# Two-layer trunk of pooled-convolution and spatial-gating mixers with gated convolutional feed-forward blocks

A Trainium2 kernel in Tile, and a series of changes to it. Each change is traced through the code, then its result is given.

The kernel keeps the residual transposed in eight `h` tiles, until `ffn1` turns it into `y`, and runs `mixer0`, `ffn0`, `mixer1` and `ffn1` in turn, each with its own SBUF pool beside the lasting pools `cp`, `wp` and `tp`. Every large product is made of three F32R matmuls over high and low parts (`mm3`, or the same three written out in `seven`), with weights loaded into `raw` and split into `whi` and `wlo` by ScalarE and VectorE, or by an accumulating DMA in `summed`. From the third pair of hidden tiles on, the feed-forward blocks compute the up projection by a seven-product scheme in `seven`, while the gate projection stays direct. Matmuls write seven rotating `mm` banks and one `aux` bank, which VectorE and ScalarE evacuate. All semaphores are generated from the recorded reads and writes, and a tile whose tag has no free slot waits until an earlier tile of that tag is released.

## The inputs

The reference program's inputs, by name, type and shape:

~~~text
x: float32 [1, 512, 1024]
norm_mix: float32 [2, 1024]
norm_ffn: float32 [2, 1024]
final_norm: float32 [1024]
w_in_even: float32 [1, 1024, 2048]
conv_a: float32 [1, 3, 512]
w_pool: float32 [1, 4, 128, 128]
pool_scale: float32 [1, 512]
w_out_even: float32 [1, 1024, 1024]
w_in_odd: float32 [1, 1024, 2048]
sgu_norm: float32 [1, 1024]
w_spatial: float32 [1, 8, 128, 128]
b_spatial: float32 [1, 8, 128]
w_out_odd: float32 [1, 1024, 1024]
w_ffn_gate: float32 [2, 1024, 2816]
w_ffn_up: float32 [2, 1024, 2816]
conv_ffn: float32 [2, 3, 2816]
b_conv_ffn: float32 [2, 2816]
w_ffn_down: float32 [2, 2816, 1024]
~~~

## The kernel

This version passes the check below.

~~~python
from contextlib import ExitStack
import concourse.bass as bass
import concourse.tile as tile
from concourse import mybir
from concourse._compat import with_exitstack
from concourse.masks import make_identity
F32 = mybir.dt.float32
F32R = mybir.dt.float32r
BF16 = mybir.dt.bfloat16
AF = mybir.ActivationFunctionType
ALU = mybir.AluOpType
PSUM = bass.MemoryType.PSUM
P = 128
D = 1024
S = 512
NK = D // P
NT = S // P
FF = 2816
NF = FF // P
EPS = 1e-6
WINDOWS = (2, 4, 8, 16)
PAD = 16
WARM = 8
LINE = 64
@with_exitstack
def tile_trunk(ctx: ExitStack, tc: tile.TileContext, x, norm_mix, norm_ffn, final_norm,
               w_in_even, conv_a, w_pool, pool_scale, w_out_even, w_in_odd, sgu_norm,
               w_spatial, b_spatial, w_out_odd, w_ffn_gate, w_ffn_up, conv_ffn,
               b_conv_ffn, w_ffn_down, out):
    nc = tc.nc
    x = x[0]
    out = out[0]
    cp = ctx.enter_context(tc.tile_pool(name="cp", bufs=1))
    wp = ctx.enter_context(tc.tile_pool(name="wp", bufs=1))
    tp = ctx.enter_context(tc.tile_pool(name="tp", bufs=2))
    ps_mm = ctx.enter_context(tc.tile_pool(name="ps_mm", bufs=7, space=PSUM))
    ps_aux = ctx.enter_context(tc.tile_pool(name="ps_aux", bufs=1, space=PSUM))
    def mm_bank(name):
        return ps_mm.tile([P, 512], F32, tag="mm", name=name)
    def aux_bank(name):
        return ps_aux.tile([P, 512], F32, tag="aux", name=name)
    idle = tp.tile([P, 512], BF16, tag="rstd", name="idle")
    nc.vector.memset(idle, 0.0)
    clock = aux_bank("clock")
    for i in range(WARM):
        nc.tensor.matmul(clock, idle[:, :P], idle, start=i == 0, stop=i == WARM - 1)
    ident = cp.tile([P, P], F32, name="ident")
    make_identity(nc, ident)
    small = cp.tile([P, LINE], F32, name="small")
    ones = small[:, :1]
    nc.gpsimd.memset(ones, 1.0)
    def params0():
        return params("0", [
            ("ca", conv_rows(conv_a[0]), 12), ("psc", rows_of(pool_scale[0]), 4),
            ("ffn", rows_of(norm_ffn[0]), NK), ("cf", conv_rows(conv_ffn[0]), 3 * NF),
            ("bf", rows_of(b_conv_ffn[0]), NF)])
    def params1():
        return params("1", [
            ("mix", rows_of(norm_mix[1]), NK), ("bsp", b_spatial[0], NK),
            ("ffn", rows_of(norm_ffn[1]), NK), ("cf", conv_rows(conv_ffn[1]), 3 * NF),
            ("bf", rows_of(b_conv_ffn[1]), NF)])
    inorder = tc.keep_in_program_order
    eps = small[:, 1:2]
    nc.gpsimd.memset(eps, EPS)
    inv_pos = small[:, PAD : 2 * PAD]
    for t in range(PAD):
        nc.gpsimd.memset(inv_pos[:, t : t + 1], 1.0 / (t + 1))
    def params(layer, rows_, queue=nc.sync):
        rows = sum(n for _, _, n in rows_)
        pk = cp.tile([P, P], F32, tag="pk", bufs=1, name=f"pk{layer}")
        at, views = 0, {}
        for key, ap, n in rows_:
            queue.dma_start(pk[at : at + n, :], ap)
            views[key] = at
            at += n
        ps = aux_bank(f"prm_ps{layer}")
        nc.tensor.transpose(ps[:, :rows], pk[:rows, :], ident[:rows, :rows])
        sb = cp.tile([P, P], F32, tag="prm0" if layer == "0" else "prm1", name=f"prm{layer}")
        nc.vector.tensor_copy(sb[:, :rows], ps[:, :rows])
        def col(key, i):
            return sb[:, views[key] + i : views[key] + i + 1]
        return col
    def rows_of(ap):
        return ap.rearrange("(r p) -> r p", p=P)
    def conv_rows(ap):
        return ap.rearrange("w (r p) -> (w r) p", p=P)
    def fetch(src, a, b, name):
        raw = wp.tile([P, a, b], F32, tag="raw", bufs=4, name=f"raw_{name}")
        nc.sync.dma_start(raw, src)
        return raw, a, b, name
    def weights(src, a, b, name):
        return parts(*fetch(src, a, b, name))
    def summed(raw, a, b, name):
        hi = wp.tile([P, a, b], F32R, tag="whi", bufs=6, name=f"whi_{name}")
        lo = wp.tile([P, a, b], F32R, tag="wlo", bufs=6, name=f"wlo_{name}")
        nc.scalar.activation(lo, raw, AF.Copy, scale=-1.0)
        nc.gpsimd.dma_start(lo, raw, accum_op=ALU.add)
        nc.scalar.activation(hi, raw, AF.Copy)
        return hi, lo
    def parts(raw, a, b, name):
        hi = wp.tile([P, a, b], F32R, tag="whi", bufs=6, name=f"whi_{name}")
        lo = wp.tile([P, a, b], F32R, tag="wlo", bufs=6, name=f"wlo_{name}")
        nc.scalar.activation(hi, raw, AF.Copy)
        nc.vector.tensor_tensor(lo, raw, hi.bitcast(F32), ALU.subtract)
        return hi, lo
    def mm3(ps, lhs, rhs, start, stop):
        nc.tensor.matmul(ps, lhs[0], rhs[0], start=start, stop=False)
        nc.tensor.matmul(ps, lhs[0], rhs[1], start=False, stop=False)
        nc.tensor.matmul(ps, lhs[1], rhs[0], start=False, stop=stop)
    def group(name, outs, ks, lhs, rhs, tail, on_done, before=None, at_end=None):
        banks = {}
        head = max(0, len(ks) - tail)
        order = [(i, j) for i in range(head) for j in outs]
        order += [(i, j) for j in outs for i in range(head, len(ks))]
        at = -1
        for i, j in order:
            if i > at and before is not None:
                before(ks[i])
            at = max(at, i)
            if j not in banks:
                banks[j] = mm_bank(f"{name}_{j}")
            mm3(banks[j], lhs(ks[i], j), rhs(ks[i], j), i == 0, i == len(ks) - 1)
            if i == len(ks) - 1 and at_end is None:
                on_done(j, banks[j])
        if at_end is not None:
            at_end()
            for j in outs:
                on_done(j, banks[j])
    h = [cp.tile([P, S], F32, tag=f"h{k}", name=f"h{k}") for k in range(NK)]
    hg = [(cp.tile([P, S], F32R, name=f"hgh{k}"), cp.tile([P, S], F32R, name=f"hgl{k}"))
          for k in range(NK)]
    def hg_k(k):
        return hg[k][0], hg[k][1]
    class Norm:
        def __init__(self, name, gain, apart=False):
            self.name, self.gain, self.n, self.apart = name, gain, 0, apart
            self.ssq = tp.tile([P, S], F32, tag="ssq", bufs=1, name=f"ssq_{name}")
        def add(self, k):
            g = self.gain(k)
            nc.scalar.activation(hg[k][0], h[k], AF.Copy, scale=g)
            nc.vector.scalar_tensor_tensor(hg[k][1], h[k], g, hg[k][0].bitcast(F32),
                                           op0=ALU.mult, op1=ALU.subtract)
            self.square(k)
        def square(self, k, order=lambda ins: ins):
            if self.n == 0:
                order(nc.scalar.activation(self.ssq, h[k], AF.Square))
            elif self.n == NK - 1 and self.apart:
                self.last = tp.tile([P, S], F32, tag="rstd", name=f"last_{self.name}")
                order(nc.scalar.activation(self.last, h[k], AF.Square))
            else:
                sq = tp.tile([P, S], F32, tag="sq", name=f"sq_{self.name}{k}")
                order(nc.scalar.activation(sq, h[k], AF.Square))
                nc.gpsimd.tensor_tensor(self.ssq, self.ssq, sq, ALU.add)
            self.n += 1
        def rstd_tokens(self):
            ps = aux_bank(f"sst_{self.name}")
            for t in range(NT):
                ts_ = slice(t * P, (t + 1) * P)
                nc.tensor.matmul(ps[:, t : t + 1], self.ssq[:, ts_], ones, start=True, stop=False)
                nc.tensor.matmul(ps[:, t : t + 1], self.last[:, ts_], ones, start=False, stop=True)
            self.cols = inv_sqrt_cols(ps[:, :NT], NT, f"{self.name}t")
        def rstd_spread(self):
            ps = aux_bank(f"ssr_{self.name}")
            for t in range(NT):
                nc.tensor.transpose(ps[:, t * P : (t + 1) * P],
                                    self.cols[:, t : t + 1].to_broadcast([P, P]), ident)
            r = tp.tile([P, S], F32, tag="rstd", name=f"rstd_{self.name}")
            nc.scalar.copy(r, ps)
            return r
        def rstd_cols(self):
            ps = aux_bank(f"ssc_{self.name}")
            for t in range(NT):
                nc.tensor.matmul(ps[:, t : t + 1], self.ssq[:, t * P : (t + 1) * P],
                                 ones, start=True, stop=True)
            return inv_sqrt_cols(ps[:, :NT], NT, f"{self.name}c")
    def work(key, n, name):
        if n == S:
            return tp.tile([P, S], F32, tag="sq", name=f"{key}_{name}")
        return tp.tile([P, LINE], F32, tag=key, bufs=1, name=f"{key}_{name}")[:, :n]
    def newton(ms, n, name, r):
        sd = work("sd", n, name)
        nc.scalar.activation(sd, ms, AF.Sqrt)
        nc.vector.reciprocal(r, sd)
        nc.vector.tensor_tensor(ms, ms, r, ALU.mult)
        nc.vector.scalar_tensor_tensor(ms, ms, -0.5, r, op0=ALU.mult, op1=ALU.mult)
    def inv_sqrt(r, ss, n, name):
        ms = work("ms", n, name)
        nc.vector.tensor_scalar(ms, ss, 1.0 / D, EPS, op0=ALU.mult, op1=ALU.add)
        newton(ms, n, name, r)
        nc.vector.scalar_tensor_tensor(r, ms, 1.5, r, op0=ALU.add, op1=ALU.mult)
    def inv_sqrt_cols(ss, n, name):
        r = tp.tile([P, LINE], F32, tag="rc", name=f"rc_{name}")[:, :n]
        inv_sqrt(r, ss, n, name)
        return r
    def split(pool, src, name, scale=1.0, tag="a", bufs=None):
        hi = pool.tile([P, S], F32R, tag=f"{tag}hi", bufs=bufs, name=f"{name}_hi")
        lo = pool.tile([P, S], F32R, tag=f"{tag}lo", bufs=bufs, name=f"{name}_lo")
        nc.scalar.activation(hi, src, AF.Copy, scale=scale)
        if isinstance(scale, float):
            nc.vector.tensor_tensor(lo, src, hi.bitcast(F32), ALU.subtract)
        else:
            nc.vector.scalar_tensor_tensor(lo, src, scale, hi.bitcast(F32),
                                           op0=ALU.mult, op1=ALU.subtract)
        return hi, lo
    def conv3(dst, src, w0, w1, w2):
        nc.vector.tensor_scalar_mul(dst, src[:, 0:S], w0)
        nc.vector.scalar_tensor_tensor(dst, src[:, 1 : S + 1], w1, dst, op0=ALU.mult, op1=ALU.add)
        nc.vector.scalar_tensor_tensor(dst, src[:, 2 : S + 2], w2, dst, op0=ALU.mult, op1=ALU.add)
    NPADDED = 3
    ROW = S + PAD
    rows3 = cp.tile([P, NPADDED * ROW + PAD], F32, name="rows3")
    padded = [rows3[:, i * ROW : i * ROW + S + 2] for i in range(NPADDED)]
    for t in padded:
        nc.gpsimd.memset(t[:, 0:2], 0.0)
    turn = [0]
    def padded_tile():
        turn[0] += 1
        return padded[turn[0] % NPADDED]
    def project(name, w, acts, ks, norm, before=None):
        for gi in range(2):
            c0 = gi * 512
            chunks = {}
            for i in range(0, len(ks), 2):
                k0 = min(ks[i], ks[i + 1])
                hi, lo = weights(
                    w[k0 * P : (k0 + 2) * P, c0 : c0 + 512].rearrange("(k p) c -> p k c", p=P),
                    2, 512, f"{name}_{gi}_{k0}")
                chunks[k0], chunks[k0 + 1] = (hi, lo, 0), (hi, lo, 1)
            def lhs(k, j):
                hi, lo, n = chunks[k]
                cs = slice(j * P, (j + 1) * P)
                return hi[:, n, cs], lo[:, n, cs]
            def done(j, ps):
                k = gi * 4 + j
                nc.vector.tensor_tensor(h[k], ps, h[k], ALU.add)
                if norm is not None:
                    norm.add(k)
            group(f"{name}{gi}", range(4), ks, lhs, lambda k, j: acts[k], 4, done,
                  before if gi == 0 else None)
    prm0 = prm1 = None
    def in_fetch(name, w, c0, k, n):
        return fetch(w[k * P : (k + n) * P, c0 : c0 + 512].rearrange("(k p) c -> p k c", p=P),
                     n, 512, f"{name}_{k}")
    def in_parts(chunks, k, raw):
        hi, lo = parts(*raw)
        for i in range(raw[1]):
            chunks[k + i] = hi[:, i, :], lo[:, i, :]
    def in_group(name, w, c0, lhs_is_weight, on_done, tail, chunks=None, before=None):
        if chunks is None:
            chunks = {}
            for k in range(0, NK, 2):
                in_parts(chunks, k, in_fetch(name, w, c0, k, 2))
        def wt(k, j):
            cs = slice(j * P, (j + 1) * P)
            return chunks[k][0][:, cs], chunks[k][1][:, cs]
        def wt_wide(k, j):
            return chunks[k]
        def tokens(k, j):
            cs = slice(j * P, (j + 1) * P)
            return hg[k][0][:, cs], hg[k][1][:, cs]
        if lhs_is_weight:
            group(name, range(4), list(range(NK)), wt, lambda k, j: hg_k(k), tail, on_done, before)
        else:
            group(name, range(4), list(range(NK)), tokens, wt_wide, tail, on_done, before)
    def mixer0():
        nonlocal prm0
        w = w_in_even[0]
        with tc.tile_pool(name="m0", bufs=1) as mp:
            prm_mix = params("mix", [("mix", rows_of(norm_mix[0]), NK)], nc.scalar)
            norm = Norm("m0", lambda k: prm_mix("mix", k), apart=True)
            zchunks = {}
            xt = {}
            def load(k, n):
                t = mp.tile([P, NT, n * P], F32, tag="four", bufs=5, name=f"xt{k}")
                nc.sync.dma_start(
                    t, x[:, k * P : (k + n) * P].rearrange("(t p) d -> p t d", p=P))
                for i in range(n):
                    xt[k + i] = t[:, :, i * P : (i + 1) * P]
                raws[k] = in_fetch("z", w, 1536, k, n)
            raws = {}
            for k, n in ((0, 1), (1, 1), (2, 2), (4, 2)):
                load(k, n)
            def turn(k):
                ps = mm_bank(f"xt_ps{k}")
                for t in range(NT):
                    nc.tensor.transpose(ps[:, t * P : (t + 1) * P], xt[k][:, t, :], ident)
                if k in raws:
                    raw, a, b, name = raws.pop(k)
                    hi = wp.tile([P, a, b], F32R, tag="whi", bufs=6, name=f"whi_{name}")
                    lo = wp.tile([P, a, b], F32R, tag="wlo", bufs=6, name=f"wlo_{name}")
                    for i in range(a):
                        zchunks[k + i] = hi[:, i, :], lo[:, i, :], raw[:, i, :]
                whi, wlo, wraw = zchunks[k]
                inorder(nc.scalar.activation(whi, wraw, AF.Copy))
                inorder(nc.vector.tensor_copy(h[k], ps))
                g = prm_mix("mix", k)
                inorder(nc.scalar.activation(hg[k][0], h[k], AF.Copy, scale=g))
                inorder(nc.vector.tensor_tensor(wlo, wraw, whi.bitcast(F32), ALU.subtract))
                inorder(nc.vector.scalar_tensor_tensor(
                    hg[k][1], h[k], g, hg[k][0].bitcast(F32), op0=ALU.mult, op1=ALU.subtract))
                norm.square(k, inorder)
                if k == 0:
                    load(6, 2)
            def ahead(k):
                for i in (0, 1) if k == 0 else (k + 1,):
                    if i < NK:
                        turn(i)
            W = S + PAD
            mix = {}
            pooled = {}
            rstd = [None]
            zs = {}
            def z_copy(g, ps):
                zs[g] = mp.tile([P, S + LINE], F32, tag="z", bufs=2, name=f"z{g}")[:, :W]
                nc.gpsimd.memset(zs[g][:, :PAD], 0.0)
                nc.scalar.copy(zs[g][:, PAD:], ps)
            def z_done(g, ps):
                if g == 0:
                    norm.rstd_tokens()
                elif g == 2:
                    rstd[0] = norm.rstd_spread()
                    z_pool(0)
                    z_pool(1)
                z_copy(g, ps)
                if g > 1:
                    z_pool(g)
            def z_pool(g):
                win, z = WINDOWS[g], zs[g]
                nc.vector.tensor_tensor(z[:, PAD:], z[:, PAD:], rstd[0], ALU.mult)
                s, step = z, 1
                while step < win:
                    s2 = mp.tile([P, S + LINE], F32, tag="zs", bufs=3, name=f"zs{g}_{step}")[:, :W]
                    lo_c = 2 * step - 1
                    nc.vector.tensor_tensor(s2[:, lo_c:], s[:, lo_c:], s[:, lo_c - step : W - step],
                                            ALU.add)
                    s, step = s2, 2 * step
                pl = mp.tile([P, S], F32, tag="pl", bufs=2, name=f"pl{g}")
                nc.vector.scalar_tensor_tensor(pl, s[:, PAD:], 1.0 / win, z[:, PAD:],
                                               op0=ALU.mult, op1=ALU.subtract)
                e = win - 1
                nc.vector.tensor_tensor(pl[:, :e], s[:, PAD : PAD + e], inv_pos[:, :e], ALU.mult)
                nc.vector.tensor_tensor(pl[:, :e], pl[:, :e], z[:, PAD : PAD + e], ALU.subtract)
                pooled[g] = split(mp, pl, f"pl{g}", tag="mix", bufs=8)
            in_group("z", w, 1536, True, z_done, 2, zchunks, ahead)
            prm0 = params0()
            wpl = mp.tile([P, 4, P], F32, name="wpl")
            nc.sync.dma_start(wpl, w_pool[0].rearrange("g c d -> c g d"))
            wpl_hi = mp.tile([P, 4, P], F32R, name="wpl_hi")
            wpl_lo = mp.tile([P, 4, P], F32R, name="wpl_lo")
            nc.scalar.activation(wpl_hi, wpl, AF.Copy)
            nc.vector.tensor_tensor(wpl_lo, wpl, wpl_hi.bitcast(F32), ALU.subtract)
            ac = {}
            def c_done(j, ps):
                if j % 2 == 0:
                    ac["pair"] = mp.tile([P, 2, S], F32, tag="four", bufs=5, name=f"ac{j}")
                t = ac["pair"][:, j % 2, :]
                nc.vector.tensor_tensor(t, ps, rstd[0], ALU.mult)
                nc.gpsimd.tensor_tensor(t, t, rstd[0], ALU.mult)
                ac[j] = t
            in_group("ac", w, 512, True, c_done, 4)
            cv = {}
            def v_done(j, ps):
                p = padded_tile()
                nc.vector.tensor_tensor(p[:, 2:], ps, ac[j], ALU.mult)
                if j % 2 == 0:
                    cv["pair"] = mp.tile([P, 2, S], F32, tag="four", bufs=5, name=f"cv{j}")
                t = cv["pair"][:, j % 2, :]
                conv3(t, p, *(prm0("ca", 4 * i + j) for i in range(3)))
                nc.gpsimd.tensor_tensor(t, t, rstd[0], ALU.mult)
                cv[j] = t
            in_group("av", w, 1024, True, v_done, 4)
            for g in range(4):
                ps = mm_bank(f"pm{g}")
                mm3(ps, (wpl_hi[:, g, :], wpl_lo[:, g, :]), pooled[g], True, True)
                mix[4 + g] = split(mp, ps, f"yb{g}", scale=prm0("psc", g), tag="mix", bufs=8)
            def b_done(j, ps):
                nc.vector.tensor_tensor(cv[j], ps, cv[j], ALU.mult)
                mix[j] = split(mp, cv[j], f"ya{j}", tag="mix", bufs=8)
            in_group("ab", w, 0, True, b_done, 4)
            nxt = Norm("f0", lambda k: prm0("ffn", k), apart=True)
            project("oe", w_out_even[0], mix, [4, 5, 6, 7, 0, 1, 2, 3], nxt)
            return nxt
    PARTS = ((0, 2), (2, 6), (6, 10), (10, 14), (14, 18), (18, 22))
    HALF = S // 2
    NP = NK // 2
    PAIRS = [k for i in range(NP) for k in (i, i + NP)]
    def ffn_weights(layer, f, order):
        cs = slice(f * P, (f + 2) * P)
        return {(key, half): fetch(
            (w_ffn_gate if key == "g" else w_ffn_up)[layer][half * 512 : (half + 1) * 512, cs]
            .rearrange("(k p) c -> p k c", p=P), 4, 256, f"{key}{layer}_{f}_{half}")
            for key, half in order}
    class Ffn:
        def __init__(self, layer, prm, norm, ap, sums):
            self.layer, self.prm, self.ap, self.acts = layer, prm, ap, {}
            self.norm, self.sums = norm, sums
            self.t23, self.t41 = {}, {}
        def conv(self, t, ft):
            ap, prm, n = self.ap, self.prm, f"{self.layer}_{ft}"
            c = ap.tile([P, S], F32, tag="c", bufs=2, name=f"c{n}")
            nc.scalar.activation(c, t[:, 0:S], AF.Copy, scale=prm("cf", ft))
            for i in (1, 2):
                nc.vector.scalar_tensor_tensor(c, t[:, i : S + i], prm("cf", i * NF + ft), c,
                                               op0=ALU.mult, op1=ALU.add)
            return c
        def silu(self, c, ft):
            s = self.ap.tile([P, S], F32, tag="s", bufs=3, name=f"s{self.layer}_{ft}")
            nc.scalar.activation(s, c, AF.Silu, bias=self.prm("bf", ft))
            return s
        def act(self, ft, s):
            self.acts[ft] = split(self.ap, s, f"a{self.layer}_{ft}", tag="a", bufs=4)
        def pair_weights(self, f, order, by_dma=""):
            ch = {}
            for key, half in order:
                name = f"{key}{self.layer}_{f}_{half}"
                raw = wp.tile([P, 4, 2 * P], F32, tag="raw", bufs=4, name=f"raw_{name}")
                w = (w_ffn_gate if key == "g" else w_ffn_up)[self.layer][:, f * P : (f + 2) * P]
                w = w.rearrange("(h k p) c -> p h k c", h=2, p=P)
                for h_ in range(2):
                    nc.sync.dma_start(raw.rearrange("p (k h) c -> p h k c", h=2)[:, h_],
                                      w[:, h_, 2 * half : 2 * half + 2])
                ch[key, half] = (summed if key in by_dma else parts)(raw, 4, 2 * P, name)
            return ch
        def direct(self, f, normed, sets, ch, before=lambda i, j: None):
            layer = self.layer
            banks = {}
            for js in sets:
                for i, k in enumerate(PAIRS):
                    for j in js:
                        before(i, j)
                        hi, lo = ch["gu"[j // 2], i // 4]
                        c = slice((j % 2) * P, (j % 2 + 1) * P)
                        if j not in banks:
                            banks[j] = mm_bank(f"gu{layer}_{f}_{j}")
                        mm3(banks[j], (hi[:, i % 4, c], lo[:, i % 4, c]), hg_k(k),
                            i == 0, i == NK - 1)
            def evacuate():
                r = self.r
                gates = []
                for j in range(2):
                    t = padded_tile()
                    if normed:
                        nc.scalar.copy(t[:, 2:], banks[j])
                    else:
                        nc.vector.tensor_tensor(t[:, 2:], banks[j], r, ALU.mult)
                    s = self.silu(self.conv(t, f + j), f + j)
                    if not normed:
                        nc.gpsimd.tensor_tensor(s, s, r, ALU.mult)
                    gates.append(s)
                for j, s in enumerate(gates):
                    nc.vector.tensor_tensor(s, banks[2 + j], s, ALU.mult)
                    self.act(f + j, s)
            return evacuate
        def normalize(self, kp):
            n, r = f"{self.layer}_{kp}", self.r
            x = self.ap.tile([P, 2, S], F32, tag="sum", bufs=3, name=f"x{n}")
            for i, k in enumerate((kp, kp + NP)):
                nc.vector.scalar_tensor_tensor(x[:, i, :], h[k], self.prm("ffn", k), r,
                                               op0=ALU.mult, op1=ALU.mult)
            def halves(dst, src):
                nc.scalar.activation(dst[0], src, AF.Copy)
                nc.vector.tensor_tensor(dst[1], src, dst[0].bitcast(F32), ALU.subtract)
            halves(hg[kp], x[:, 0, :])
            halves(hg[kp + NP], x[:, 1, :])
            b11, b12 = x[:, 0, :HALF], x[:, 0, HALF:]
            b21, b22 = x[:, 1, :HALF], x[:, 1, HALF:]
            t = self.ap.tile([P, 4, HALF], F32, tag="sum", bufs=3, name=f"t{n}")
            nc.vector.tensor_tensor(t[:, 1, :], b22, b12, ALU.subtract)
            nc.vector.tensor_tensor(t[:, 0, :], t[:, 1, :], b11, ALU.add)
            nc.vector.tensor_tensor(t[:, 3, :], b12, b11, ALU.subtract)
            nc.vector.tensor_tensor(t[:, 2, :], b21, t[:, 0, :], ALU.subtract)
            self.t23[kp] = self.sums(kp)
            t41 = self.ap.tile([P, 2, 2, HALF], F32R, name=f"t41_{n}")
            self.t41[kp] = t41[:, 0], t41[:, 1]
            for (hi, lo), src in ((self.t23[kp], t[:, :2, :]), (self.t41[kp], t[:, 2:, :])):
                if kp < 2:
                    halves((hi, lo), src)
                    continue
                nc.scalar.activation(lo, src, AF.Copy, scale=-1.0)
                nc.gpsimd.dma_start(lo, src, accum_op=ALU.add)
                nc.scalar.activation(hi, src, AF.Copy)
        def moving(self, product, kp):
            if product in (1, 2, 3):
                k = kp if product == 1 else kp + NP
                c = slice(HALF, S) if product == 3 else slice(0, HALF)
                return hg[k][0][:, c], hg[k][1][:, c]
            if product in (6, 7):
                return tuple(t[:, product - 6, :] for t in self.t23[kp])
            return tuple(t[:, {4: 0, 5: 1}[product], :] for t in self.t41[kp])
        def seven(self, f):
            layer, ap, n = self.layer, self.ap, f"{self.layer}_{f}"
            raws = ffn_weights(layer, f, [(key, half) for key in "ug" for half in range(2)])
            r0, r1 = raws["u", 0][0], raws["u", 1][0]
            stat = {}
            def pair(name):
                return [wp.tile([P, 2, 4, P], F32R, tag=f"w{x}", bufs=6, name=f"w{x}_{name}_{n}")
                        for x in ("hi", "lo")]
            def halves(hi, lo, src):
                nc.scalar.activation(hi, src, AF.Copy)
                nc.vector.tensor_tensor(lo, src, hi.bitcast(F32), ALU.subtract)
            def put(product, hi_lo, i):
                stat[product] = hi_lo[0][:, i], hi_lo[1][:, i]
            w = pair("a11")
            halves(w[0][:, 0], w[1][:, 0], r0[:, :, :P])
            put(1, w, 0)
            gate = [parts(*raws["g", 0])]
            s23 = ap.tile([P, 2, 4, P], F32, tag="sum", bufs=3, name=f"s23_{n}")
            s14 = ap.tile([P, 2, 4, P], F32, tag="sum", bufs=3, name=f"s14_{n}")
            nc.vector.tensor_tensor(s14[:, 0], r0[:, :, P:], r1[:, :, P:], ALU.add)
            nc.vector.tensor_tensor(s23[:, 0], s14[:, 0], r0[:, :, :P], ALU.subtract)
            nc.vector.tensor_tensor(s23[:, 1], r0[:, :, :P], r0[:, :, P:], ALU.subtract)
            w = pair("s23")
            halves(*w, s23)
            put(6, w, 0)
            put(7, w, 1)
            gate.append(parts(*raws["g", 1]))
            nc.vector.tensor_tensor(s14[:, 1], r1[:, :, :P], s23[:, 0], ALU.subtract)
            w = pair("s14")
            halves(*w, s14)
            put(5, w, 0)
            put(3, w, 1)
            hi, lo = summed(*raws["u", 1])
            for i, product in enumerate((2, 4)):
                c = slice(i * P, (i + 1) * P)
                stat[product] = hi[:, :, c], lo[:, :, c]
            BANK = {1: "a", 6: "a", 7: "a", 4: "a", 5: "e", 3: "e", 2: "b"}
            banks, opened = {}, set()
            def multiply(product):
                at = BANK[product]
                if at not in banks:
                    banks[at] = mm_bank(f"u{at}{n}")
                ps = banks[at][:, :HALF]
                hi, lo = stat[product]
                for kp in range(NP):
                    b_hi, b_lo = self.moving(product, kp)
                    a_hi, a_lo = hi[:, kp, :], lo[:, kp, :]
                    for l, r, end in ((a_hi, b_hi, False), (a_hi, b_lo, False),
                                      (a_lo, b_hi, kp == NP - 1)):
                        nc.tensor.matmul(ps, l, r, start=at not in opened, stop=end,
                                         skip_group_check=True)
                        opened.add(at)
                return ps
            def gates(half):
                for k in PAIRS[half * 4 : half * 4 + 4]:
                    for j in range(2):
                        if j not in banks:
                            banks[j] = mm_bank(f"g{j}{n}")
                        hi, lo = gate[k // 4]
                        c = slice(j * P, (j + 1) * P)
                        mm3(banks[j], (hi[:, k % 4, c], lo[:, k % 4, c]), hg_k(k),
                            k == PAIRS[0], k == PAIRS[-1])
            kept = ap.tile([P, 3, HALF], F32, tag="kept", bufs=1, name=f"kept{n}")
            def keep(i, ps):
                nc.scalar.copy(kept[:, i, :], ps)
            def add(i, ps):
                nc.vector.tensor_tensor(kept[:, i, :], ps, kept[:, i, :], ALU.add)
            keep(0, multiply(1))
            gates(0)
            keep(1, multiply(6))
            gates(1)
            c, s = [], []
            for j in range(2):
                t = padded_tile()
                nc.scalar.copy(t[:, 2:], banks[j])
                c.append(self.conv(t, f + j))
            keep(2, multiply(7))
            for j in range(2):
                s.append(self.silu(c[j], f + j))
            ps = multiply(5)
            p2 = multiply(2)
            add(2, ps)
            add(0, p2)
            ps = multiply(4)
            nc.vector.tensor_tensor(s[1][:, HALF:], kept[:, 2, :], s[1][:, HALF:], ALU.mult)
            nc.vector.tensor_tensor(s[1][:, :HALF], ps, s[1][:, :HALF], ALU.mult)
            self.act(f + 1, s[1])
            add(1, multiply(3))
            s0 = s[0].rearrange("p (a b) -> p a b", a=2)
            nc.vector.tensor_tensor(s0, kept[:, :2, :], s0, ALU.mult)
            self.act(f, s[0])
        def hidden(self, f, before=lambda i, j: None):
            if f == 0:
                def first(i, j):
                    before(i, j)
                    if (i, j) == (1, 0):
                        self.norm.rstd_tokens()
                    elif (i, j) == (2, 2):
                        self.r = self.norm.rstd_spread()
                ch = self.pair_weights(0, [("g", 0), ("u", 0), ("g", 1), ("u", 1)])
                rest = self.direct(0, False, (range(4),), ch, first)
                self.ch = self.pair_weights(2, [("g", 0), ("g", 1), ("u", 0), ("u", 1)], "g")
                for kp in range(NP):
                    self.normalize(kp)
                rest()
            elif f == 2:
                self.direct(2, True, ((0, 1), (2, 3)), self.ch)()
            else:
                self.seven(f)
    def ffn0(norm):
        nonlocal prm1
        with tc.tile_pool(name="f0", bufs=1) as ap:
            def sums(kp):
                return [ap.tile([P, 2, HALF], F32R, name=f"t23{i}_{kp}") for i in "hl"]
            ffn = Ffn(0, prm0, norm, ap, sums)
            nxt = None
            for a, b in PARTS:
                for f in range(a, b, 2):
                    ffn.hidden(f)
                if b == NF:
                    prm1 = params1()
                    nxt = Norm("m1", lambda k: prm1("mix", k))
                project(f"d0_{a}", w_ffn_down[0], ffn.acts, list(range(a, b)), nxt)
            return nxt
    def mixer1(norm):
        w = w_in_odd[0]
        with tc.tile_pool(name="m1", bufs=1) as mp:
            g_bc = mp.tile([P, 1, D], F32, name="g_bc")
            nc.scalar.dma_start(g_bc, sgu_norm.rearrange("(o l) d -> o l d", o=1)
                                .to_broadcast([P, 1, D]))
            ws = mp.tile([P, NK, P], F32, tag="v", bufs=4, name="ws")
            nc.scalar.dma_start(ws, w_spatial[0].rearrange("h t s -> t h s"))
            nc.gpsimd.affine_select(out=ws, in_=ws, pattern=[[0, NK], [-1, P]],
                                    compare_op=ALU.is_ge, fill=0.0, base=0, channel_multiplier=1)
            wsT_hi = mp.tile([P, NK, P], F32R, name="wsT_hi")
            wsT_lo = mp.tile([P, NK, P], F32R, name="wsT_lo")
            for q in range(2):
                ps = aux_bank(f"wst{q}")
                for i in range(4):
                    nc.tensor.transpose(ps[:, i * P : (i + 1) * P], ws[:, 4 * q + i, :], ident)
                hi = wsT_hi[:, 4 * q : 4 * q + 4, :]
                pv = ps.rearrange("p (h t) -> p h t", t=P)
                nc.scalar.activation(hi, pv, AF.Copy)
                nc.vector.tensor_tensor(wsT_lo[:, 4 * q : 4 * q + 4, :], pv, hi.bitcast(F32),
                                        ALU.subtract)
            rcol = []
            def r_of(t):
                if not rcol:
                    rcol.append(norm.rstd_cols())
                return rcol[0][:, t : t + 1]
            v = [mp.tile([P, D], F32, tag="v", bufs=4, name=f"v{t}") for t in range(NT)]
            ssv = mp.tile([P, 4, PAD], F32, name="ssv")[:, :, :NT]
            def v_done(half):
                def done(t, ps):
                    dst = v[t][:, half * 512 : (half + 1) * 512]
                    nc.scalar.activation(dst, ps, AF.Gelu, scale=r_of(t))
                    sq = tp.tile([P, S], F32, tag="sq", name=f"sqv{half}_{t}")
                    nc.scalar.activation(sq, dst, AF.Square, accum_out=ssv[:, half, t : t + 1])
                return done
            in_group("v0", w, 1024, False, v_done(0), 2)
            in_group("v1", w, 1536, False, v_done(1), 4)
            nc.vector.tensor_tensor(ssv[:, 0, :], ssv[:, 0, :], ssv[:, 1, :], ALU.add)
            rv = inv_sqrt_cols(ssv[:, 0, :], NT, "v")
            vn = []
            for half in range(2):
                hi = mp.tile([P, NT, S], F32R, tag="vn", bufs=4, name=f"vnh{half}")
                lo = mp.tile([P, NT, S], F32R, tag="vn", bufs=4, name=f"vnl{half}")
                for t in range(NT):
                    src = v[t][:, half * 512 : (half + 1) * 512]
                    nc.scalar.activation(hi[:, t, :], src, AF.Copy, scale=rv[:, t : t + 1])
                    nc.vector.scalar_tensor_tensor(lo[:, t, :], src, rv[:, t : t + 1],
                                                   hi[:, t, :].bitcast(F32),
                                                   op0=ALU.mult, op1=ALU.subtract)
                vn.append((hi, lo))
            u, gt, mix = {}, {}, {}
            def u_done(half):
                u[half] = mp.tile([P, NT, S], F32, tag="u", bufs=2, name=f"u{half}")
                def done(t, ps):
                    nc.scalar.activation(u[half][:, t, :], ps, AF.Gelu, scale=r_of(t))
                return done
            def by_chunk(ap):
                return ap.rearrange("p (n c) -> p n c", c=P)
            def spatial(j):
                ps = mm_bank(f"sp{j}")
                cs = slice(j % 4 * P, (j % 4 + 1) * P)
                mm3(ps, (wsT_hi[:, j, :], wsT_lo[:, j, :]),
                    (vn[j // 4][0][:, :, cs], vn[j // 4][1][:, :, cs]), True, True)
                if j % 2 == 0:
                    gt["pair"] = mp.tile([P, 2, S], F32, tag="v", bufs=4, name=f"gt{j}")
                g = by_chunk(gt["pair"][:, j % 2, :])
                nc.vector.tensor_tensor(
                    g, by_chunk(ps),
                    g_bc[:, :, j * P : (j + 1) * P].to_broadcast([P, NT, P]), ALU.mult)
                gt[j] = g
            def gated(j):
                nc.vector.scalar_tensor_tensor(
                    gt[j], gt[j], prm1("bsp", j), u[j // 4][:, :, j % 4 * P : (j % 4 + 1) * P],
                    op0=ALU.add, op1=ALU.mult)
            def turned(j):
                half, i = j // 4, j % 4
                if i == 0:
                    mix["t", half] = [mp.tile([P, 4, S], F32R, tag="vn", bufs=4,
                                              name=f"mx{half}_{n}") for n in range(2)]
                ps = mm_bank(f"mT{j}")
                for t in range(NT):
                    nc.tensor.transpose(ps[:, t * P : (t + 1) * P], gt[j][:, t, :], ident)
                hi, lo = (x[:, i, :] for x in mix["t", half])
                nc.scalar.activation(hi, ps, AF.Copy)
                nc.vector.tensor_tensor(lo, ps, hi.bitcast(F32), ALU.subtract)
                mix[j] = hi, lo
            in_group("u0", w, 0, False, u_done(0), 4)
            for j in range(NK):
                spatial(j)
                if j < 4:
                    gated(j)
            def first_half(k):
                if 2 <= k < 6:
                    turned(k - 2)
            in_group("u1", w, 512, False, u_done(1), 4, before=first_half)
            for j in range(4, 8):
                gated(j)
            def second_half(k):
                if 1 <= k < 4:
                    for j in ((4,), (5,), (6, 7))[k - 1]:
                        turned(j)
            nxt = Norm("f1", lambda k: prm1("ffn", k), apart=True)
            project("oo", w_out_odd[0], mix, list(range(NK)), nxt, before=second_half)
            return nxt
    def ffn1(norm):
        with tc.tile_pool(name="f1", bufs=1) as ap:
            def sums(kp):
                return [cp.tile([P, 2, HALF], F32R, tag=f"h{k}", name=f"t23_{k}")
                        for k in (kp, kp + NP)]
            ffn = Ffn(1, prm1, norm, ap, sums)
            acts = ffn.acts
            y = [ap.tile([P, D], F32, name=f"y{t}") for t in range(NT)]
            ssf = ap.tile([P, NT, PAD], F32, name="ssf")[:, :, :2]
            def turn_residual(t, half):
                ps = mm_bank(f"hT{t}_{half}")
                for i in range(4):
                    nc.tensor.transpose(ps[:, i * P : (i + 1) * P],
                                        h[half * 4 + i][:, t * P : (t + 1) * P], ident)
                nc.scalar.copy(y[t][:, half * 512 : (half + 1) * 512], ps)
            def before(i, j):
                if i < 2:
                    turn_residual(j, i)
            for a, b in PARTS:
                for f in range(a, b, 2):
                    ffn.hidden(f, before=before)
                last = b == NF
                if last:
                    fin = wp.tile([P, D], F32, tag="raw", bufs=4, name="fin")
                    nc.scalar.dma_start(
                        fin, final_norm.rearrange("(o d) -> o d", o=1).to_broadcast([P, D]))
                    root = small[:, 2:3]
                    nc.scalar.activation(root, eps, AF.Sqrt)
                ch = {}
                for ft in range(a, b):
                    ch[ft] = weights(w_ffn_down[1][ft * P : (ft + 1) * P, :]
                                     .rearrange("(k p) c -> p k c", p=P), 1, D, f"dn1_{ft}")
                def lhs(ft, j):
                    ts_ = slice((j // 2) * P, (j // 2 + 1) * P)
                    return acts[ft][0][:, ts_], acts[ft][1][:, ts_]
                def rhs(ft, j):
                    c = slice((j % 2) * 512, (j % 2 + 1) * 512)
                    return ch[ft][0][:, 0, c], ch[ft][1][:, 0, c]
                yf = {}
                def done(j, ps):
                    t, half = j // 2, j % 2
                    dst = y[t][:, half * 512 : (half + 1) * 512]
                    nc.vector.tensor_tensor(dst, ps, dst, ALU.add)
                    if not last:
                        return
                    sq = tp.tile([P, S], F32, tag="sq", name=f"sqf{j}")
                    ss = ssf[:, t, half : half + 1]
                    nc.scalar.activation(sq, dst, AF.Square, accum_out=ss)
                    yf[half] = ap.tile([P, S], F32, tag="s", bufs=3, name=f"yf{j}")
                    nc.vector.tensor_tensor(yf[half], dst, fin[:, half * 512 : (half + 1) * 512],
                                            ALU.mult)
                    if half == 0:
                        nc.vector.tensor_scalar(ss, ss, 1.0 / D, EPS, op0=ALU.mult, op1=ALU.add)
                        return
                    ms = ssf[:, t, 0:1]
                    nc.vector.scalar_tensor_tensor(ms, ss, 1.0 / D, ms, op0=ALU.mult, op1=ALU.add)
                    r = tp.tile([P, LINE], F32, tag="rc", name=f"rc_fin{t}")[:, :1]
                    newton(ms, 1, f"fin{t}", r)
                    nc.vector.tensor_scalar(ms, ms, 1.5, None, op0=ALU.add)
                    for c in range(2):
                        cs = slice(c * 512, (c + 1) * 512)
                        nc.vector.tensor_scalar(y[t][:, cs], yf[c], r, ms,
                                                op0=ALU.mult, op1=ALU.mult)
                        nc.sync.dma_start(out[t * P : (t + 1) * P, cs], y[t][:, cs])
                group8(f"dn{a}", list(range(a, b)), lhs, rhs, 4, done)
    def group8(name, ks, lhs, rhs, tail, on_done):
        banks = {}
        head = max(0, len(ks) - tail)
        order = [(i, j) for i in range(head) for j in range(8)]
        order += [(i, j) for j in range(8) for i in range(head, len(ks))]
        for i, j in order:
            if j not in banks:
                banks[j] = mm_bank(f"{name}_{j}") if j < 7 else aux_bank(f"{name}_{j}")
            mm3(banks[j], lhs(ks[i], j), rhs(ks[i], j), i == 0, i == len(ks) - 1)
            if i == len(ks) - 1:
                on_done(j, banks[j])
    n = mixer0()
    n = ffn0(n)
    n = mixer1(n)
    ffn1(n)
_INS = ["x", "norm_mix", "norm_ffn", "final_norm", "w_in_even", "conv_a", "w_pool", "pool_scale",
        "w_out_even", "w_in_odd", "sgu_norm", "w_spatial", "b_spatial", "w_out_odd", "w_ffn_gate",
        "w_ffn_up", "conv_ffn", "b_conv_ffn", "w_ffn_down"]
_OUTS = [((1, 512, 1024), "float32")]
def kernel(**inputs):
    import numpy as _np
    import concourse.bacc as _bacc
    import concourse.tile as _tile
    from concourse import mybir as _mybir
    from concourse.bass_utils import run_bass_kernel_spmd as _run
    nc = _bacc.Bacc("TRN2", target_bir_lowering=False, num_devices=1)
    arrays, args = {}, []
    for name in _INS:
        a = _np.ascontiguousarray(inputs[name])
        arrays[f"in_{name}_dram"] = a
        args.append(nc.dram_tensor(f"in_{name}_dram", a.shape, _mybir.dt.from_np(a.dtype),
                                   kind="ExternalInput").ap())
    for i, (shape, dtype) in enumerate(_OUTS):
        dt = _mybir.dt.from_np(_np.dtype(dtype))
        args.append(nc.dram_tensor(f"out_{i}_dram", shape, dt, kind="ExternalOutput").ap())
    with _tile.TileContext(nc) as tc:
        tile_trunk(tc, *args)
    r = _run(nc, [arrays], core_ids=[0])
    return r.results[0]["out_0_dram"]
~~~

## The check

Each version is built for the chip and then run in the instruction-level simulator with its race detector on. The run must end, and the outputs must be finite and agree with the reference within bounds. A version can fail by a data race (a PSUM bank conflict among them), a semaphore race, a deadlock, NaN or inf, wrong values, a read of memory that it has not written, or a refusal by the build. The simulator fills memory that was never written with NaN and refuses most reads of bytes that still belong to an earlier tile. Tile gives a tile its slot at its first write; tiles of one tag take their slots in the order in which the code first writes them, while other ready work may be reordered; a deadlock over slots is found when the kernel is built.

## Change 1, to the kernel above

~~~diff
--- before.py
+++ after.py
@@ -49,6 +49,8 @@
     small = cp.tile([P, LINE], F32, name="small")
     ones = small[:, :1]
     nc.gpsimd.memset(ones, 1.0)
+    ones_r = cp.tile([P, P], F32R, name="ones_r")
+    nc.gpsimd.tensor_copy(ones_r, ones.to_broadcast([P, P]))
     def params0():
         return params("0", [
             ("ca", conv_rows(conv_a[0]), 12), ("psc", rows_of(pool_scale[0]), 4),
@@ -75,7 +77,7 @@
             at += n
         ps = aux_bank(f"prm_ps{layer}")
         nc.tensor.transpose(ps[:, :rows], pk[:rows, :], ident[:rows, :rows])
-        sb = cp.tile([P, P], F32, tag="prm0" if layer == "0" else "prm1", name=f"prm{layer}")
+        sb = cp.tile([P, P], F32, tag=f"prm{layer}", name=f"prm{layer}")
         nc.vector.tensor_copy(sb[:, :rows], ps[:, :rows])
         def col(key, i):
             return sb[:, views[key] + i : views[key] + i + 1]
@@ -91,15 +93,15 @@
     def weights(src, a, b, name):
         return parts(*fetch(src, a, b, name))
     def summed(raw, a, b, name):
-        hi = wp.tile([P, a, b], F32R, tag="whi", bufs=6, name=f"whi_{name}")
-        lo = wp.tile([P, a, b], F32R, tag="wlo", bufs=6, name=f"wlo_{name}")
+        hi = wp.tile([P, a, b], F32R, tag="whi", bufs=5, name=f"whi_{name}")
+        lo = wp.tile([P, a, b], F32R, tag="wlo", bufs=5, name=f"wlo_{name}")
         nc.scalar.activation(lo, raw, AF.Copy, scale=-1.0)
         nc.gpsimd.dma_start(lo, raw, accum_op=ALU.add)
         nc.scalar.activation(hi, raw, AF.Copy)
         return hi, lo
     def parts(raw, a, b, name):
-        hi = wp.tile([P, a, b], F32R, tag="whi", bufs=6, name=f"whi_{name}")
-        lo = wp.tile([P, a, b], F32R, tag="wlo", bufs=6, name=f"wlo_{name}")
+        hi = wp.tile([P, a, b], F32R, tag="whi", bufs=5, name=f"whi_{name}")
+        lo = wp.tile([P, a, b], F32R, tag="wlo", bufs=5, name=f"wlo_{name}")
         nc.scalar.activation(hi, raw, AF.Copy)
         nc.vector.tensor_tensor(lo, raw, hi.bitcast(F32), ALU.subtract)
         return hi, lo
@@ -152,6 +154,17 @@
                 order(nc.scalar.activation(sq, h[k], AF.Square))
                 nc.gpsimd.tensor_tensor(self.ssq, self.ssq, sq, ALU.add)
             self.n += 1
+        def rstd(self):
+            ps = aux_bank(f"ss_{self.name}")
+            hi = tp.tile([P, S], F32R, tag="sq", name=f"ssh_{self.name}")
+            lo = tp.tile([P, S], F32R, tag="sq", name=f"ssl_{self.name}")
+            nc.scalar.activation(hi, self.ssq, AF.Copy)
+            nc.vector.tensor_tensor(lo, self.ssq, hi.bitcast(F32), ALU.subtract)
+            nc.tensor.matmul(ps, ones_r, hi, start=True, stop=False)
+            nc.tensor.matmul(ps, ones_r, lo, start=False, stop=True)
+            r = tp.tile([P, S], F32, tag="rstd", name=f"rstd_{self.name}")
+            inv_sqrt(r, ps, S, self.name)
+            return r
         def rstd_tokens(self):
             ps = aux_bank(f"sst_{self.name}")
             for t in range(NT):
@@ -267,7 +280,7 @@
         w = w_in_even[0]
         with tc.tile_pool(name="m0", bufs=1) as mp:
             prm_mix = params("mix", [("mix", rows_of(norm_mix[0]), NK)], nc.scalar)
-            norm = Norm("m0", lambda k: prm_mix("mix", k), apart=True)
+            norm = Norm("m0", lambda k: prm_mix("mix", k))
             zchunks = {}
             xt = {}
             def load(k, n):
@@ -286,8 +299,8 @@
                     nc.tensor.transpose(ps[:, t * P : (t + 1) * P], xt[k][:, t, :], ident)
                 if k in raws:
                     raw, a, b, name = raws.pop(k)
-                    hi = wp.tile([P, a, b], F32R, tag="whi", bufs=6, name=f"whi_{name}")
-                    lo = wp.tile([P, a, b], F32R, tag="wlo", bufs=6, name=f"wlo_{name}")
+                    hi = wp.tile([P, a, b], F32R, tag="whi", bufs=5, name=f"whi_{name}")
+                    lo = wp.tile([P, a, b], F32R, tag="wlo", bufs=5, name=f"wlo_{name}")
                     for i in range(a):
                         zchunks[k + i] = hi[:, i, :], lo[:, i, :], raw[:, i, :]
                 whi, wlo, wraw = zchunks[k]
@@ -309,23 +322,13 @@
             mix = {}
             pooled = {}
             rstd = [None]
-            zs = {}
-            def z_copy(g, ps):
-                zs[g] = mp.tile([P, S + LINE], F32, tag="z", bufs=2, name=f"z{g}")[:, :W]
-                nc.gpsimd.memset(zs[g][:, :PAD], 0.0)
-                nc.scalar.copy(zs[g][:, PAD:], ps)
             def z_done(g, ps):
-                if g == 0:
-                    norm.rstd_tokens()
-                elif g == 2:
-                    rstd[0] = norm.rstd_spread()
-                    z_pool(0)
-                    z_pool(1)
-                z_copy(g, ps)
-                if g > 1:
-                    z_pool(g)
-            def z_pool(g):
-                win, z = WINDOWS[g], zs[g]
+                if rstd[0] is None:
+                    rstd[0] = norm.rstd()
+                win = WINDOWS[g]
+                z = mp.tile([P, S + LINE], F32, tag="z", bufs=2, name=f"z{g}")[:, :W]
+                nc.gpsimd.memset(z[:, :PAD], 0.0)
+                nc.scalar.copy(z[:, PAD:], ps)
                 nc.vector.tensor_tensor(z[:, PAD:], z[:, PAD:], rstd[0], ALU.mult)
                 s, step = z, 1
                 while step < win:
@@ -380,7 +383,7 @@
             nxt = Norm("f0", lambda k: prm0("ffn", k), apart=True)
             project("oe", w_out_even[0], mix, [4, 5, 6, 7, 0, 1, 2, 3], nxt)
             return nxt
-    PARTS = ((0, 2), (2, 6), (6, 10), (10, 14), (14, 18), (18, 22))
+    PARTS = ((0, 6), (6, 12), (12, 18), (18, 22))
     HALF = S // 2
     NP = NK // 2
     PAIRS = [k for i in range(NP) for k in (i, i + NP)]
@@ -408,7 +411,7 @@
             nc.scalar.activation(s, c, AF.Silu, bias=self.prm("bf", ft))
             return s
         def act(self, ft, s):
-            self.acts[ft] = split(self.ap, s, f"a{self.layer}_{ft}", tag="a", bufs=4)
+            self.acts[ft] = split(self.ap, s, f"a{self.layer}_{ft}", tag="a", bufs=6)
         def pair_weights(self, f, order, by_dma=""):
             ch = {}
             for key, half in order:
@@ -493,7 +496,7 @@
             r0, r1 = raws["u", 0][0], raws["u", 1][0]
             stat = {}
             def pair(name):
-                return [wp.tile([P, 2, 4, P], F32R, tag=f"w{x}", bufs=6, name=f"w{x}_{name}_{n}")
+                return [wp.tile([P, 2, 4, P], F32R, tag=f"w{x}", bufs=5, name=f"w{x}_{name}_{n}")
                         for x in ("hi", "lo")]
             def halves(hi, lo, src):
                 nc.scalar.activation(hi, src, AF.Copy)
@@ -782,7 +785,7 @@
                 group8(f"dn{a}", list(range(a, b)), lhs, rhs, 4, done)
     def group8(name, ks, lhs, rhs, tail, on_done):
         banks = {}
-        head = max(0, len(ks) - tail)
+        head = len(ks) - tail
         order = [(i, j) for i in range(head) for j in range(8)]
         order += [(i, j) for j in range(8) for i in range(head, len(ks))]
         for i, j in order:
~~~

The change sums `mixer0`'s squares through a new `ones_r` matmul in `rstd`, gives `whi` and `wlo` five slots instead of six, and regroups `PARTS` into runs of up to six with six `a` slots. Two things are to be checked: whether five `whi` and `wlo` slots let `seven` and a six-tile `group8` proceed without deadlock, and whether the pools open during `ffn1` fit in SBUF together.

With this diff every request under `whi` and `wlo`, in `summed`, `parts`, `turn` and `pair`, asks for five slots. `seven` writes six pairs in the order `a11`, `g` half 0, `s23`, `g` half 1, `s14`, `u` half 1. The sixth waits for `a11`, which after its own split only the matmuls of `keep(0, multiply(1))` read. `multiply(1)` needs `hg` and one bank but no later pair, so it ends and frees the slot. A six-tile `group8` has `head` 6 - 4 = 2, so all eight products of `ch[a]` precede the first read of `ch[a + 5]`. That pair takes the slot of `ch[a]`, and no circle forms.

In KiB per partition, `cp` is 57.5 with `ones_r` and a third `prm` tag, `wp` is 16 + 20 + 20 = 56 and `tp` is 11. `f1` holds `c` 4, `s` 6, `ahi` and `alo` 24, `sum` 12, `t41` 16, `kept` 3, `y` 16 and `ssf` 0.25, which is 81.25, the largest of the four phase pools. The total is 205.75, below the 208 usable by the Trainium skill, "SBUF — State Buffer".

Verdict: it passes the check.

Result: the version passed the check.

## Change 2, to the kernel above

~~~diff
--- before.py
+++ after.py
@@ -49,6 +49,8 @@
     small = cp.tile([P, LINE], F32, name="small")
     ones = small[:, :1]
     nc.gpsimd.memset(ones, 1.0)
+    ones_r = cp.tile([P, P], F32R, name="ones_r")
+    nc.gpsimd.tensor_copy(ones_r, ones.to_broadcast([P, P]))
     def params0():
         return params("0", [
             ("ca", conv_rows(conv_a[0]), 12), ("psc", rows_of(pool_scale[0]), 4),
~~~

The change adds to `cp` a `[P, P]` F32R tile, `ones_r`, filled by a GpSimd copy of the broadcast `ones` column, and no other line reads it. Two things are to be checked: whether the copy into `ones_r` reads `ones` only after its memset has completed, and whether `cp` with `ones_r` still fits in SBUF beside `wp`, `tp` and the largest phase pool.

`ones` is `small[:, :1]`, filled by `nc.gpsimd.memset(ones, 1.0)`. The added `nc.gpsimd.tensor_copy(ones_r, ones.to_broadcast([P, P]))` is traced after it and reads the same bytes. The read after write is recorded and its wait generated, so the first place holds.

In KiB per partition, `cp` holds `ident`, `pk`, `prm0` and `prm1` at 0.5 each, `small` 0.25, `h` 16, `hg` 32 and `rows3` 6.25. That is 56.5, and 57 with `ones_r`. `wp` holds `raw` 16, `whi` 24 and `wlo` 24, which is 64. `tp` holds `rstd` 4, `ssq` 2, `sq` 4, and 1 for `sd`, `ms` and `rc`, which is 11. The three come to 132.

The largest phase pool is `m1`: `g_bc` 4, `v` 16, `wsT_hi` and `wsT_lo` 8, `ssv` 0.25, `vn` 32 and `u` 16, which is 76.25. The sum is 208.25. The Trainium skill, "SBUF — State Buffer", gives 224 - 16 = 208 usable, so `m1` cannot be placed.

Verdict: the build refuses it.

Result: the version was refused by the build.

~~~text
ValueError: Not enough space for pool "m1" with 76.25 kb per partition, max_allocated=0 in MemoryType.SB. There was 75.84375 kb per partition left
  Pool allocated at kernel.py:618
  line 821, in kernel: tile_trunk(tc, *args)
~~~

## Change 3, on top of change 1

~~~diff
--- before.py
+++ after.py
@@ -111,7 +111,7 @@
         nc.tensor.matmul(ps, lhs[1], rhs[0], start=False, stop=stop)
     def group(name, outs, ks, lhs, rhs, tail, on_done, before=None, at_end=None):
         banks = {}
-        head = max(0, len(ks) - tail)
+        head = len(ks) - tail
         order = [(i, j) for i in range(head) for j in outs]
         order += [(i, j) for j in outs for i in range(head, len(ks))]
         at = -1
@@ -147,7 +147,7 @@
             if self.n == 0:
                 order(nc.scalar.activation(self.ssq, h[k], AF.Square))
             elif self.n == NK - 1 and self.apart:
-                self.last = tp.tile([P, S], F32, tag="rstd", name=f"last_{self.name}")
+                self.last = tp.tile([P, S], F32, tag="last", bufs=1, name=f"last_{self.name}")
                 order(nc.scalar.activation(self.last, h[k], AF.Square))
             else:
                 sq = tp.tile([P, S], F32, tag="sq", name=f"sq_{self.name}{k}")
~~~

The change computes `head` in `group` as `len(ks) - tail` without a lower bound, and moves `self.last` from the `rstd` tag to a one-slot `last` tag of its own. Two things are to be checked: whether every call of `group` passes at least `tail` entries in `ks`, and whether `tp` with the added `last` slot fits in SBUF beside `cp`, `wp` and each phase pool.

`group` is called from `in_group` and `project`. `in_group` passes `list(range(NK))`, eight entries, with tail 2 or 4, so `head` is 6 or 4. `project` passes tail 4: both mixers give it eight entries, and `ffn0` gives `list(range(a, b))`. In the version it starts from, `PARTS` is `((0, 6), (6, 12), (12, 18), (18, 22))`, so the lengths are 6, 6, 6 and 4 and `head` is 2 or 0. At 0 the first list is empty and the second covers every index from 0. No call makes `head` negative, so the order is unchanged. Two tiles take the one `last` slot, and `rstd_tokens` reads the first in `ffn0` before `mixer1` writes the second.

In KiB per partition, `tp` holds `rstd` 4, `ssq` 2, `sq` 4, `sd`, `ms` and `rc` 1, and now `last` 2, which is 13. `cp` is 57.5 and `wp` 56, so the three take 126.5. The phase pools are `m0` 73.25, `f0` 81, `m1` 76.25 and `f1` 81.25. The largest total is 207.75, and the Trainium skill, "SBUF — State Buffer", leaves 224 - 16 = 208.

Verdict: it passes the check.

Result: the version passed the check.
